# A change to a kernel

A Trainium2 kernel in raw Bass. Each change is traced through the code before it is run; then its result is given, and at the end why.

## The inputs

From the reference program:

~~~python
D_MODEL = 2048
BATCH = 1
SEQ = 256
DEPTH = 1
DEC_BATCH = 8
DEC_SEQ = 8
PAST_LEN = 1024
PAGE_SIZE = 128
HEAD_DIM = 64
A_HEADS = 16
A_PATTERNS = ((128, 1), (512, 4), (2048, 16))
A_WIN = max(w for w, _ in A_PATTERNS)
B_HEADS = 16
B_KV_HEADS = 2
B_GROUP = B_HEADS // B_KV_HEADS
B_WIN = 128
A_WIDTH = A_HEADS * HEAD_DIM
B_WIDTH = B_HEADS * HEAD_DIM
B_KV_WIDTH = B_KV_HEADS * HEAD_DIM
MIX_WIDTH = A_WIDTH + B_WIDTH
IN_WIDTH = 3 * A_WIDTH + B_WIDTH + 2 * B_KV_WIDTH
ATTN_SCALE = HEAD_DIM ** -0.5
N_BUCKETS = 32
MAX_EXACT = N_BUCKETS // 2
MAX_DISTANCE = A_WIN
MEM_LEN = 256
MEM_HEADS = 4
MEM_HEAD_DIM = 128
MEM_WIDTH = MEM_HEADS * MEM_HEAD_DIM
PEER_HEADS = 8
PEER_NKEYS = 128
PEER_EXPERTS = PEER_NKEYS * PEER_NKEYS
PEER_DKEY = 256
PEER_TOPK = 16
TOKEN_BLOCK = 128
BLK = 128
EPS = 1e-6
kernel_name = "hybrid_dilated_swa_peer_decoder_step"
~~~

The reference program's inputs, by name, type and shape:

~~~text
x_prompt: float32 [1, 256, 2048]
x_sample: float32 [8, 8, 2048]
cache_a_k: float32 [1, 8, 1024, 16, 64]
cache_a_v: float32 [1, 8, 1024, 16, 64]
cache_b_k: float32 [1, 8, 128, 2, 64]
cache_b_v: float32 [1, 8, 128, 2, 64]
cache_mem_k: float32 [1, 8, 256, 4, 128]
cache_mem_v: float32 [1, 8, 256, 4, 128]
mem_prompt: float32 [1, 256, 2048]
ln_mix: float32 [1, 2048]
w_in: float32 [1, 2048, 4352]
ln_a_out: float32 [1, 1024]
ln_b_out: float32 [1, 1024]
w_out: float32 [1, 2048, 2048]
b_sinks: float32 [1, 16]
rel_bias: float32 [32, 32]
ln_cross: float32 [1, 2048]
ln_mem: float32 [1, 2048]
w_cq: float32 [1, 2048, 512]
w_ckv: float32 [1, 2048, 1024]
w_co: float32 [1, 512, 2048]
ln_ffn: float32 [1, 2048]
w_pq: float32 [1, 2048, 2048]
sub_keys_1: float32 [1, 128, 128]
sub_keys_2: float32 [1, 128, 128]
expert_u: float32 [1, 16384, 2048]
expert_v: float32 [1, 16384, 2048]
ln_final: float32 [2048]
~~~

## The kernel

This version passes the check below. Parts that the changes do not touch are left out, as marked.

~~~python
import math
from contextlib import ExitStack
import numpy as np
import concourse.bass as bass
from concourse import mybir
F32 = mybir.dt.float32
U32 = mybir.dt.uint32
ALU = mybir.AluOpType
ACT = mybir.ActivationFunctionType
AX_X = mybir.AxisListType.X
P = 128
D = 2048
KT = D // P
NP_TOK, NS_TOK = 256, 64
NT = NP_TOK + NS_TOK
REQ, QPR = 8, 8
# ... lines 17 to 19 left out
MEM, MEM_HEADS, MEM_DH = 256, 4, 128
# ... lines 21 to 23 left out
T_QA, T_KA, T_QB, T_KB, T_VA, T_VB, T_IN = 0, 8, 16, 24, 25, 33, 34
# ... lines 25 to 30 left out
C_IN, C_OUT, C_CQ, C_CO, C_PQ = 8, 42, 58, 62, 66
WR_N = 4
PH, PK, NKEY = 8, 16, 128
SLOTS = PH * PK
W_IN, W_OUT = 8, 42
URING, VRING = 3, 4
FEW = 16
REST = NT - P
DENSE = REST - FEW
NCH = NKEY
UB = 4
EXPS, TAIL = 64, 80
TURN = 92
MAP_LO, MAP_HI = 100, 124
MAPS = DENSE // 4
ROWS = SLOTS + FEW
ROWS_AHEAD = 50
ROWS_BEFORE = 141
def rows_with(c):
    return 2 if c % 3 == 0 else 1
DOTS_DONE = next(c for c in range(MAP_LO, MAP_HI) if sum(rows_with(i) for i in range(MAP_LO, c + 1)) >= ROWS - ROWS_BEFORE)
FEW_OUT = 96
FIRST_TILE, THE_REST = 0, 1
COLS = (slice(0, P), slice(P, NT))
WIDTH = (P, REST)
# ... lines 56 to 64 stand in the diff
    return stage, g, f // 4 if stage == "co" else f
STREAM = list(dict.fromkeys(weights_of(tile) for tile in TILES))
POS = {chunk: C_OUT + i for i, chunk in enumerate(STREAM)}
FREED = {weights_of(tile): DONE[tile] for tile in TILES}
IN_WALL = {"out": C_OUT, "cq": C_CQ, "co": C_CO, "pq": C_PQ}
C_END = C_OUT + len(STREAM)
def slot_at(pos):
    return (pos - C_OUT) % WR_N
def arrivals(pos):
    return 16 * ((C_OUT + WR_N - 1 - slot_at(pos)) // WR_N + (pos - C_OUT) // WR_N + 1)
OUT_WITH = {0: ((0, 1), (2,), (3, 4)), 1: ((5,), (6, 7), (8, 9)), 2: ((10,), (11, 12), (13, 14)), 3: ((15,), (), ())}
def out_with(n):
    return OUT_WITH[n] if n in OUT_WITH else ((), (), ())
W_END = W_OUT + len(TILES)
W_U, W_V = W_END, W_END + NCH
GROUPS = [(0, 0, 1), (0, 1, 1), (0, 2, 2), (0, 4, 2), (0, 6, 2), (2, 0, 2), (2, 2, 2), (1, 0, 2), (1, 2, 2), (1, 4, 2), (1, 6, 2)]
OF_FIRST, OF_SAMPLE = 5, 7
LAST_OF = {0: OF_FIRST, 2: OF_SAMPLE, 1: len(GROUPS)}
EXP_OF = {0: 1, 2: 2, 1: 3}
HEADS_OF = {0: PH, 1: PH, 2: PH // 2}
# ... lines 85 to 91 left out
def build(nc, d):
    with ExitStack() as ctx:
# ... lines 94 to 101 left out
        BIG = region("BIG", NCH * DENSE + (URING + 2) * D)
        OT = BIG[:, 0:KT * NT]
        QK = BIG[:, 5120:16000]
# ... lines 105 to 132 left out
        def norm_room(at, n):
            sq_g = BIG[:, at:at + 4 * n].rearrange("p (r t) -> p r t", r=4)
            acc_g = BIG[:, at + 4 * n:at + 6 * n].rearrange("p (r t) -> p r t", r=2)
            return sq_g, acc_g, BIG[:, at + 6 * n:at + 8 * n], BIG[:, at + 8 * n:at + 10 * n]
        sq2, acc2, rms2, rs2 = zip(norm_room(16832, P), norm_room(18112, REST))
        sq_own = [BIG[:, 32256 + k * P:32384 + k * P] if k < 4 else HT[:, 1392 + k * P:1520 + k * P] for k in range(KT)]
        sq_rest = [BIG[:, 24576 + k * REST:24576 + (k + 1) * REST] for k in range(KT)]
        h_own = [QK[:, (T_QA if k < 8 else T_QB - 8) * NT + k * NT:][:, 0:P] for k in range(KT)]
# ... lines 141 to 168 left out
        probsT_c = [BIG[:, at:at + 512].rearrange("p (b c) -> p b c", b=2) for at in (16000, 10240)]
# ... lines 170 to 174 left out
        vm = [BIG[:, at:at + 1024] for at in (4096, 13440, 22528, 23552)]
        qp_first = [BIG[:, at + f % 8 * P:at + (f % 8 + 1) * P] for at, lo in ((6656, 0), (16832, 8)) for f in range(lo, lo + 8)]
# ... lines 177 to 182 left out
        qp = BIG[:, 0:KT * P].rearrange("p (f t) -> p f t", f=KT)
        qs = BIG[:, KT * P:KT * REST].rearrange("p (v z a t) -> p v z a t", v=PH // 2, z=2, a=2)
        sc = [BIG[:, 14784:16832], BIG[:, 16832:18880], BIG[:, 18880:19904]]
        tk = BIG[:, 20032:22336]
        top_v = tk[:, 0:256].rearrange("p (h z k) -> p h z k", h=PH, z=2)
        top_i = tk[:, 256:512].bitcast(U32).rearrange("p (h z k) -> p h z k", h=PH, z=2)
        top_f = tk[:, 512:768].rearrange("p (h z k) -> p h z k", h=PH, z=2)
        best = tk[:, 768:896].rearrange("p (h k) -> p h k", h=PH)
        pos = tk[:, 896:1024].bitcast(U32).rearrange("p (h k) -> p h k", h=PH)
# ... lines 192 to 194 left out
        gexp = [tk[:, 1664 + t * P:1792 + t * P].rearrange("p (h k) -> p h k", h=PH)[:, 0:HEADS_OF[t], :] for t in range(3)]
# ... lines 196 to 203 left out
        pick = VB[:, 3 * ROWS + 3 * DENSE:3 * ROWS + 3 * DENSE + FEW]
        exp_f = [[tk[:, 2048:2176], tk[:, 2176:2304]], [hole[0], hole[1]], [hole[3][:, 0:64], hole[4][:, 0:64]]]
        turned = [VB[:, 3 * ROWS + z * DENSE:3 * ROWS + (z + 1) * DENSE] for z in range(3)]
        late = sub_keys[:, 0:DENSE]
        hot = [[HT[:, (8 * z + 4 * b) * NT:(8 * z + 4 * b + 4) * NT].rearrange("p (j t) -> p j t", t=NT)[:, :, 0:P] for b in range(2)] for z in range(2)]
        junk, g_row = HT[:, 0:D], HT[:, D:2 * D]
        sq_f = BIG[:, 0:KT * REST].rearrange("p (r t) -> p r t", r=KT)
        rms_f, rs_f = VB[:, 3 * ROWS:3 * ROWS + REST], VB[:, 3 * ROWS + REST:3 * ROWS + 2 * REST]
        XT_by = XT[:, :].rearrange("p (k t) -> p k t", t=NT)
        HT_by = HT[:, :].rearrange("p (k t) -> p k t", t=NT)
        x_tok = XT_by[:, :, 0:P]
        def rows_of(x):
            return x.rearrange("p (k c) -> p k c", k=KT)
        low = ctx.enter_context(nc.psum_tensor("low", [P, 2048], F32))[:, :]
        big = ctx.enter_context(nc.psum_tensor("big", [P, 2048], F32))[:, :]
        bank = [half[:, i * 512:(i + 1) * 512] for half in (low, big) for i in range(4)]
        GROUP, CROSS, FFN = 0, 1, 2
        def tile_out(stage, g, f):
            if g == FIRST_TILE:
# ... lines 223 to 229 stand in the diff
        LAST_ORDER = (*range(8, KT), *range(8))
        final_sum = bank[4][:, 0:REST]
        u_out = [bank[r][:, 0:DENSE] for r in range(UB)]
        v_all = [bank[k // 2][:, (k % 2) * REST:(k % 2 + 1) * REST] for k in range(KT)]
        s_const, s_x, s_tab = sem("consts_in"), sem("x_in"), sem("tables_in")
        s_memx = [sem(f"mem_in{i}") for i in range(4)]
        s_mask, s_kb, s_vb = sem("mask_in"), sem("kb_in"), sem("vb_in")
        s_w = [sem(f"chunk_in{i}") for i in range(WR_N)]
        s_used = sem("chunk_used")
        s_eps = sem("eps_set")
        s_sq, s_sqadd, s_ss = sem("squares"), sem("squares_added"), sem("square_sums")
        s_rms, s_rs, s_h = sem("rms"), sem("inv_rms"), sem("normed")
        s_ev = sem("evacuated")
        s_memout, s_memev = sem("mem_out"), sem("mem_kept")
        s_memcol, s_memrc, s_memrs = sem("mem_sum_columns"), sem("mem_rms_columns"), sem("mem_inverses")
        s_bias, s_biasev = sem("bias_ready"), sem("bias_kept")
        s_vt, s_vtev = sem("values_turned"), sem("values_kept")
        s_padz = sem("rows_zero")
        s_S, s_max, s_exp, s_nrm = sem("p_scores"), sem("p_max"), sem("p_exp"), sem("p_normed")
# ... lines 249 to 264 left out
        s_xadd, s_qev, s_pev = both("stream_added"), both("cross_queries"), both("peer_queries")
# ... lines 266 to 269 left out
        s_xt, s_ht = sem("tile0_turned"), sem("tile0_rows")
        s_grow = sem("gain_row_in")
        s_sc, s_scev = sem("k_scores"), sem("k_scores_kept")
# ... lines 273 to 303 left out
        KEPT = {v: i + 1 for i, v in enumerate((0, 1, 2, 3, 5, 4, 6, 7, 9, 8))}
# ... lines 305 to 313 left out
        def _(sp):
            def mem_part(i):
                part = slice(i * 4 * MEM, (i + 1) * 4 * MEM)
                sp.dma_start(mem_x[:, part], d["memT"][:, part]).then_inc(s_memx[i], 16)
# ... lines 318 to 331 left out
            with sp.Fori(0, 8) as i:
                for r in range(WR_N):
                    sp.wait_ge(s_used, i * WR_N + (C_IN + r - WR_N + 1))
                    sp.dma_start(WR[:, r * D:(r + 1) * D], d["wall"][bass.ds(i * WR_N + (C_IN + r), 1)].rearrange("o p w -> (o p) w")).then_inc(s_w[r], 16)
                    for name in ("ka", "va"):
                        src = d[name + "_flat"][bass.ds(i * WR_N + r, 1)].rearrange("o p w -> (o p) w")
                        dst = d[name + "_out"][bass.ds(i * WR_N + r, 1)].rearrange("o p w -> (o p) w")
                        sp.dma_start(dst, src).then_inc(s_copy, 16)
# ... lines 340 to 342 left out
            sp.wait_ge(s_ev, T_IN)
            sp.dma_start(d["kaT_new"], QK[:, T_KA * NT:T_QB * NT]).then_inc(s_attout, 16)
            sp.dma_start(d["kbT_new"], QK[:, T_KB * NT:T_VA * NT]).then_inc(s_attout, 16)
            sp.wait_ge(s_vtev, 9)
            sp.dma_start(d["v_new"], VT_flat[:, 0:2 * VW]).then_inc(s_attout, 16)
            sp.dma_start(d["v_new_s"], VT_flat[0:NS_TOK, 2 * VW:3 * VW]).then_inc(s_attout, 16)
            sp.wait_ge(s_kb, 16)
            sp.dma_start(d["kb_out"], HT[:, 4080:5104]).then_inc(s_attout, 16)
            sp.wait_ge(s_vb, 16)
            sp.dma_start(d["vb_out"], VB[:, :]).then_inc(s_attout, 16)
            def mem_keys(g):
                sp.dma_start(km.rearrange("p (n w) -> p n w", n=4), d["kmT"][4 * g:4 * g + 4].rearrange("n p w -> p n w")).then_inc(s_km[g], 16)
            def mem_values(g):
                for n in range(4):
                    sp.dma_start(vm[n], d["vm"][4 * g + n]).then_inc(s_vm[g], 16)
            for chunk in STREAM:
                pos, (stage, g, f) = POS[chunk], chunk
                before = pos - WR_N
                if before == POS["out", 1, 15]:
# ... lines 362 to 371 stand in the diff
                    sp.wait_ge(s_max, (4, 8, HEADS, HEADS)[pos - C_OUT])
                else:
                    sp.wait_ge(s_used, FREED[STREAM[before - C_OUT]])
                slot = slot_at(pos)
                sp.dma_start(WR[:, slot * D:(slot + 1) * D], d["wall"][IN_WALL[stage] + f]).then_inc(s_w[slot], 16)
            for table, first in (("uT", W_U), ("vC", W_V)):
                with sp.Fori(0, NCH // WR_N) as i:
                    for r in range(WR_N):
                        slot = slot_at(C_END + r)
                        sp.wait_ge(s_used, i * WR_N + (first + r - WR_N + 1))
                        sp.dma_start(WR[:, slot * D:(slot + 1) * D], d[table][bass.ds(i * WR_N + r, 1)].rearrange("o p w -> (o p) w")).then_inc(s_w[slot], 16)
            sp.wait_ge(s_y, 1)
            sp.dma_start(d["y_first"], h_tok).then_inc(s_out, 16)
            for q in range(4):
                sp.wait_ge(s_y, 1 + 4 * (q + 1))
                sp.dma_start(d["y_rest"][:, q * 4 * REST:(q + 1) * 4 * REST].rearrange("p (k t) -> p k t", t=REST), XT_by[:, 4 * q:4 * q + 4, P:NT]).then_inc(s_out, 16)
            sp.wait_ge(s_copy, 2 * 32 * 16)
            sp.wait_ge(s_attout, 6 * 16)
            sp.wait_ge(s_memout, 2 * 16)
            sp.wait_ge(s_out, 5 * 16)
        @block.gpsimd
        def _(pool):
# ... lines 394 to 410 left out
            for n in range(1, REQ + 1):
                if n < REQ:
                    for at, j in enumerate(KEY_ORDER):
                        pool.wait_ge(s_krused, 8 * (n - 1) + at + 1)
# ... lines 415 to 419 left out
            for n in range(ROWS):
                if n < SLOTS:
                    c = next(c for c, (t, h, k) in enumerate(GROUPS) if t == 0 and h <= n // PK < h + k)
                    pool.wait_ge(s_idx, c + 1)
                else:
                    pool.wait_ge(s_few, 16 * PH)
# ... lines 426 to 435 left out
        def _(act):
# ... lines 437 to 454 left out
            def square(g, u, k):
                before = 16 * (u - 1) + k - 4
                if before >= 0:
                    act.wait_ge(s_gadd[g], before + 1)
                if u == CROSS:
                    act.wait_ge(s_xadd[g], k + 1)
                if u == FFN:
                    act.wait_ge(s_xadd[g], KT + k + 1)
                nc.scalar.activation(sq2[g][:, k % 4], XT[:, k * NT:(k + 1) * NT][:, COLS[g]], ACT.Square).then_inc(s_gsq[g], 1)
# ... lines 464 to 468 left out
            def root(g, u):
# ... lines 470 to 472 left out
                n, parts = WIDTH[g], 2 if u == GROUP else 1
# ... lines 474 to 482 left out
            for n in range(2):
                act.wait_ge(s_used, W_IN)
                act.wait_ge(s_memrs, 2)
                nc.scalar.activation(mem_v[:, n * 512:(n + 1) * 512], bank[4 + n], ACT.Copy, scale=mem_rs_col[:, 2 * n:2 * n + 1]).then_inc(s_memev, 1)
# ... lines 487 to 489 left out
            for n in range(9):
# ... lines 491 to 495 left out
                nc.scalar.activation(VT[0:m, t, q * 512:q * 512 + w], bank[3 + n % 2][0:m, 0:w], ACT.Copy).then_inc(s_vtev, 1)
            def exp_p(p):
                pb, b = probs_p[:, p % 2], 16 * (p % 2)
                act.wait_ge(s_max, p + 1)
                for s in range(2):
                    for q, (lo, hi) in enumerate(((0, 256), (256, 384))):
# ... lines 502 to 508 left out
            def turned_p(p):
                for s in range(2):
# ... lines 511 to 513 left out
                    nc.scalar.activation(probsT_p[:, s, :], bank[s][:, 0:384], ACT.Copy).then_inc(s_Tev, 1)
# ... lines 515 to 531 left out
            def turned_c(v):
                act.wait_ge(s_cT, v + 1)
                if v - 2 in V_REQ:
                    act.wait_ge(s_cV, V_REQ.index(v - 2) + 1)
                elif v >= 2:
                    act.wait_ge(s_cO, KEPT[v - 2])
                nc.scalar.activation(probsT_of(v), turn_out(v), ACT.Copy).then_inc(s_cTev, 1)
            for n in range(REQ):
# ... lines 540 to 545 left out
                if n == 3:
                    square(FIRST_TILE, CROSS, 15)
                    root(FIRST_TILE, CROSS)
# ... lines 549 to 552 left out
                nc.scalar.activation(pT_a[0:NEWK, 0:P], bank[2][0:NEWK, 0:P], ACT.Copy)
                nc.scalar.activation(pT_a[:, P:384], bank[2][:, P:384], ACT.Copy).then_inc(s_sTev, 1)
                act.wait_ge(s_sT, 3 * n + 2)
                nc.scalar.activation(pT_a[:, 384:896], bank[3][:, 0:512], ACT.Copy).then_inc(s_sTev, 1)
                act.wait_ge(s_sT, 3 * n + 3)
                nc.scalar.activation(pT_b[:, 0:P], bank[7][:, 256:384], ACT.Copy)
                nc.scalar.activation(pT_b[0:NEWK, P:2 * P], bank[7][0:NEWK, 384:512], ACT.Copy).then_inc(s_sTev, 1)
                if n in (5, 6):
                    turned_c(2 * (n - 5))
                    turned_c(2 * (n - 5) + 1)
                for part in out_with(n) if n < 3 else ():
                    for f in part:
                        square(FIRST_TILE, CROSS, f)
            for k in range(4):
                square(FIRST_TILE, FFN, k)
            act.wait_ge(s_sPev, 4 * REQ)
            for k in range(12):
                square(FIRST_TILE, FFN, 4 + k)
                rest_square(k)
            root(FIRST_TILE, FFN)
            for k in range(12, KT):
                rest_square(k)
            root(THE_REST, GROUP)
            def keep_query(g, f):
                act.wait_ge(s_used, DONE["pq", g, f])
                src = tile_out("pq", g, f)
# ... lines 579 to 586 stand in the diff
                nc.scalar.activation(sc[t][:, h * 256:(h + n) * 256], key_bank(c)[:, 0:256 * n], ACT.Copy).then_inc(s_scev, 1)
            def keep_rows(i, to, src):
                act.wait_ge(s_xt, i)
                nc.scalar.activation(to, src, ACT.Copy).then_inc(s_ht, 1)
            for f in range(3):
                keep_query(FIRST_TILE, f)
            keep_scores(0)
            keep_query(FIRST_TILE, 3)
            keep_rows(1, h_tok, big)
            square(THE_REST, CROSS, 0)
# ... lines 597 to 613 stand in the diff
                if it >= 1:
                    turned_c(4 + it - 1)
                if 4 + it - 2 in V_REQ:
# ... lines 617 to 635 stand in the diff
                with act.Fori(lo // UB, hi // UB) as i:
                    for r in range(UB):
                        act.wait_ge(s_used, i * UB + (W_U + r + 1))
                        nc.scalar.activation(C[:, bass.ds(i * (UB * DENSE) + r * DENSE, DENSE)], u_out[r], ACT.Gelu).then_inc(s_dev, 1)
            dense_gelu(0, EXPS)
            for t in (0, 2, 1):
                act.wait_ge(s_gx, LAST_OF[t])
                nc.scalar.activation(gexp[t], gexp[t], ACT.Exp).then_inc(s_gxe, 1)
            dense_gelu(EXPS, TAIL)
            act.wait_ge(s_gates, 3)
            for h in range(PH):
                act.dma_start(chosen[FEW * h:FEW * (h + 1), :, SLOTS:ROWS], few_src[:, :, h * PK:(h + 1) * PK]).then_inc(s_few, 16)
            dense_gelu(TAIL, MAP_LO)
            def weigh_hots(g):
                act.wait_ge(s_hot, g + 1)
                for j in range(4):
                    x = hot[0][g % 2][:, j]
                    nc.scalar.activation(x, x, ACT.Copy, scale=turned[2][:, 4 * g + j:4 * g + j + 1]).then_inc(s_weighed, 1)
            weigh_hots(0)
            weigh_hots(1)
            for c in range(MAP_LO, NCH):
                for g in maps_of(c):
# ... lines 658 to 660 left out
                    src = bank[4 + g % 4].rearrange("p (t c) -> p c t", t=4)[:, c:NCH, :]
                    nc.scalar.activation(C_by[:, c:NCH, 4 * g:4 * g + 4], src, ACT.Copy).then_inc(s_gcp, 1)
# ... lines 663 to 679 left out
            for at, k in enumerate(LAST_ORDER):
                act.wait_ge(s_fx, at + 1)
                nc.scalar.activation(sq_f[:, at, :], XT_by[:, k, P:NT], ACT.Square).then_inc(s_fsq, 1)
# ... lines 683 to 685 left out
        def _(dve):
# ... lines 687 to 719 left out
            def group_inverse(g, u):
                w = (2 if u == GROUP else 1) * WIDTH[g]
# ... lines 722 to 724 left out
            def group_norm(g, u, k):
                x, gain = ((OT, G_AB), (XT, G_CROSS), (XT, G_FFN))[u]
                at = WIDTH[g] if u == GROUP and k >= 8 else 0
                out = h_own[k] if u == CROSS and g == FIRST_TILE else (OT if u == GROUP else HT)[:, k * NT:(k + 1) * NT][:, COLS[g]]
                nc.vector.scalar_tensor_tensor(out=out, in0=x[:, k * NT:(k + 1) * NT][:, COLS[g]],
                                               scalar=gain[:, k:k + 1], in1=rs2[g][:, at:at + WIDTH[g]], op0=ALU.mult, op1=ALU.mult).then_inc(s_gh[g], 1)
            def add_to_stream(g, u, k):
                stage = "out" if u == CROSS else "co"
                dve.wait_ge(s_used, DONE[stage, g, k])
                x = XT[:, k * NT:(k + 1) * NT][:, COLS[g]]
                nc.vector.tensor_tensor(x, x, tile_out(stage, g, k), ALU.add).then_inc(s_xadd[g], 1)
# ... lines 736 to 833 left out
            def pads(n):
# ... lines 835 to 841 left out
                for s in range(2):
                    rows = slice(64 * s, 64 * s + 64)
# ... lines 844 to 864 left out
            def pair_s(n):
# ... lines 866 to 875 left out
                for s in range(2):
                    rows = slice(64 * s, 64 * s + 64)
                    ins = nc.vector.tensor_scalar(o_pair[rows, 64:128], bank[7][rows, 64 * s:64 * s + 64], stat[rows, b + 6:b + 7], None, ALU.mult)
                ins.then_inc(s_sOev, 1)
            def keep_s(n):
                dve.wait_ge(s_sP, n + 1)
                t0 = NP_TOK + QPR * n
                for m in range(2):
                    for s in range(2):
                        dst = OT[64 * s:64 * s + 64, m * 8 * NT:(m + 1) * 8 * NT].rearrange("p (j t) -> p j t", t=NT)[:, :, t0:t0 + QPR]
                        if m == 0:
                            src = bank[7][0:64, 128:256].rearrange("p (j a q) -> p j a q", a=2, q=QPR)[:, :, s, :]
                        else:
                            src = bank[7][64:128, 128 + 64 * s:192 + 64 * s].rearrange("p (j q) -> p j q", q=QPR)
                        nc.vector.tensor_copy(dst, src).then_inc(s_sPev, 1)
# ... lines 891 to 896 left out
            def keep_cross_query(g, f):
                dve.wait_ge(s_used, DONE["cq", g, f])
                nc.vector.tensor_copy(qc[g][:, f, :], tile_out("cq", g, f)).then_inc(s_qev[g], 1)
            def pads_c(r):
                if r:
                    dve.wait_ge(s_cS, V_REQ[0] + 1)
                for h in range(4):
                    dst = qpad_c[:, :, h, QPR * h:QPR * (h + 1)]
                    src = qc[1][:, h, P + 32 * r:P + 32 * r + 32].rearrange("p (n q) -> p n q", q=QPR)
                    nc.vector.tensor_copy(dst, src).then_inc(s_cpad, 1)
# ... lines 907 to 922 left out
            def out_requests(r):
                dve.wait_ge(s_cO, KEPT[V_REQ[r]])
                for h in range(4):
                    src = bank[5][:, 0:P].rearrange("p (n h q) -> p n h q", n=4, h=4)[:, :, h, :]
                    dst = oc[1][:, h, P + 32 * r:P + 32 * r + 32].rearrange("p (n q) -> p n q", q=QPR)
                    ins = nc.vector.tensor_copy(dst, src)
# ... lines 929 to 934 left out
            for n in range(REQ):
# ... lines 936 to 938 left out
                for f in before_scores:
                    add_to_stream(FIRST_TILE, CROSS, f)
# ... lines 941 to 950 left out
                if n == 3:
                    group_square(FIRST_TILE, CROSS, 14)
                    group_square(FIRST_TILE, CROSS, 15)
# ... lines 954 to 958 left out
                for f in (*with_scores, *with_turn):
                    add_to_stream(FIRST_TILE, CROSS, f)
                if n < 3:
                    for f in range(max(5 * n - 1, 0), 5 * n + 4):
                        group_square(FIRST_TILE, CROSS, f)
                if n == 3:
                    group_inverse(FIRST_TILE, CROSS)
                    for k in range(KT):
                        group_norm(FIRST_TILE, CROSS, k)
# ... lines 968 to 987 left out
            group_inverse(THE_REST, GROUP)
            for k in range(KT):
                group_norm(THE_REST, GROUP, k)
            def top_k(src, values, indices, n):
                for half in range(2):
                    o = slice(8 * half, 8 * half + 8)
                    for x in range(n):
                        ins = nc.vector.max(values(x)[:, o], src(x))
                    link(ins)
                    for x in range(n):
                        ins = nc.vector.max_index(indices(x)[:, o], values(x)[:, o], src(x))
                    link(ins)
                    if half == 0:
                        for x in range(n):
                            ins = nc.vector.match_replace(src(x), values(x)[:, o], src(x), -3e38)
                        link(ins)
            pos_flat = pos.rearrange("p h k -> p (h k)")
            def sub_keys_of(c):
                t, h, n = GROUPS[c]
                dve.wait_ge(s_scev, c + 1)
                top_k(lambda x: sc[t][:, (2 * h + x) * P:(2 * h + x + 1) * P], lambda x: top_v[:, h + x // 2, x % 2, :], lambda x: top_i[:, h + x // 2, x % 2, :], 2 * n)
            def sums_of(c):
                t, h, n = GROUPS[c]
                hs, mine = slice(h, h + n), slice(h * 256, (h + n) * 256)
# ... lines 1012 to 1016 left out
                e = slice(h * PK, (h + n) * PK)
                at = [slice(z * SLOTS + h * PK, z * SLOTS + (h + n) * PK) for z in range(2)]
                nc.vector.tensor_scalar(pos_i[:, at[0]], pos_flat[:, e], 4, None, ALU.logical_shift_right)
                link(nc.vector.tensor_scalar(pos_i[:, at[1]], pos_flat[:, e], 15, None, ALU.bitwise_and))
                for z in range(2):
                    ins = nc.vector.tensor_copy(pos_f[:, at[z]], pos_i[:, at[z]])
                link(ins)
            def experts_of(c):
                t, h, n = GROUPS[c]
                hs, mine = slice(h, h + n), slice(h * 256, (h + n) * 256)
                e = slice(h * PK, (h + n) * PK)
                at = [slice(z * SLOTS + h * PK, z * SLOTS + (h + n) * PK) for z in range(2)]
                oh = sc[t][:, mine].rearrange("p (s i) -> p s i", i=PK)
                oh4 = sc[t][:, mine].rearrange("p (h k i) -> p h k i", h=n, k=PK)
                for z in range(2):
                    link(nc.vector.tensor_tensor(oh, pos_f[:, at[z]].unsqueeze(2).broadcast_to([P, n * PK, PK]), iota16.unsqueeze(1).broadcast_to([P, n * PK, PK]), ALU.is_equal))
# ... lines 1033 to 1055 left out
                    nc.vector.scalar_tensor_tensor(out=h_few, in0=row, scalar=weight, in1=h_few, op0=ALU.mult, op1=ALU.add).then_inc(s_vsum, 1)
                else:
                    nc.vector.scalar_tensor_tensor(out=x_tok, in0=rows_of(row), scalar=weight, in1=x_tok, op0=ALU.mult, op1=ALU.add).then_inc(s_vsum, 1)
            def choose_part(c, part):
                (sub_keys_of, sums_of, experts_of)[part](c)
            later = [(c, part) for c in range(3, len(GROUPS)) for part in range(3)]
            row = [0]
            def next_row():
                u_dot(row[0])
                row[0] += 1
            for part in range(3):
                choose_part(0, part)
            for k in range(KT):
                add_to_stream(THE_REST, CROSS, k)
                group_square(THE_REST, CROSS, k)
                if k == 0:
                    nc.vector.memset(BIG[:, 11264:11776], 0.0)
                    for h in range(4):
                        nc.vector.tensor_scalar(own_head[:, h, :], ident, is_head[:, h:h + 1], None, ALU.mult)
                    link(nc.vector.tensor_reduce(pick, ident.rearrange("p (h t) -> p t h", t=FEW), AX_X, ALU.add))
# ... lines 1076 to 1084 stand in the diff
            group_inverse(THE_REST, CROSS)
            for k in range(KT):
                group_norm(THE_REST, CROSS, k)
            for f in range(4):
                keep_cross_query(THE_REST, f)
                if f < 3:
                    next_row()
            dve.wait_ge(s_qev[1], 4)
            pads_c(0)
            for it in range(9):
                v = 4 + it
                if 1 <= it <= 6:
                    norm_c(v - 1)
                if it < 6:
                    max_c(v)
                if it == 1:
                    pads_c(1)
                if 4 <= it <= 6:
                    out_c(v - 3)
                if it == 4:
                    out_requests(0)
                next_row()
            out_c(9)
            out_requests(1)
            for k in range(KT):
# ... lines 1110 to 1116 stand in the diff
            for k in range(KT):
# ... lines 1118 to 1123 stand in the diff
                next_row()
            dve.wait_ge(s_ht, 3)
            while row[0] < ROWS_BEFORE:
                n = row[0]
                if n % 3 == 0 and later:
                    choose_part(*later.pop(0))
                    if not later:
                        first = slice(0, FEW)
                        link(nc.vector.scalar_tensor_tensor(out=eidx_f[first], in0=exp_f[1][0][first], scalar=float(NKEY), in1=exp_f[1][1][first], op0=ALU.mult, op1=ALU.add))
                        link(nc.vector.tensor_copy(eidx_few[first], eidx_f[first]))
                if n == ROWS_AHEAD + 3 * 3 * (len(GROUPS) - OF_FIRST) + 2:
                    assert not later
                    for t in (0, 2, 1):
                        weigh(t)
                next_row()
            dve.wait_ge(s_turn, 1)
            dve.wait_ge(s_few, 16 * PH)
            own = P - FEW
            for z in range(3):
                nc.vector.tensor_copy(turned[z][:, 0:own], bank[6][:, z * P + FEW:(z + 1) * P])
# ... lines 1144 to 1153 left out
            def apply_gates(g):
# ... lines 1155 to 1157 left out
                src = bank[4 + g % 4].rearrange("p (t c) -> p c t", t=4)[:, 0:c, :]
                dst = C_by[:, 0:c, 4 * g:4 * g + 4]
                nc.vector.tensor_tensor(dst, dst, src, ALU.mult).then_inc(s_gmul, 1)
# ... lines 1161 to 1167 left out
            for c in range(MAP_LO, NCH):
# ... lines 1169 to 1174 left out
                for _ in range(rows_with(c)):
                    if row[0] < ROWS:
                        next_row()
# ... lines 1178 to 1186 left out
            for at, k in enumerate(LAST_ORDER):
                dve.wait_ge(s_vlast, at // 2 * 2 + 2)
# ... lines 1189 to 1202 left out
        def _(pe):
# ... lines 1204 to 1214 left out
            def own_group_sum(g):
                out, sq_g, n = sum_out(g, GROUP), (sq_own, sq_rest)[g], WIDTH[g]
# ... lines 1217 to 1267 left out
            for n in range(9):
# ... lines 1269 to 1273 left out
                for f in range(nf):
                    src = QK[:, (T_VA + 4 * q + f) * NT + t * P:(T_VA + 4 * q + f) * NT + t * P + m]
                    ins = nc.tensor.transpose(bank[3 + n % 2][0:m, f * P:(f + 1) * P], src, ident)
# ... lines 1277 to 1285 left out
            for n, (g, a, b) in enumerate(((0, 0, 512), (0, 512, USED + WIN), (1, 0, P + WIN))):
# ... lines 1287 to 1293 left out
            def scores_p(p):
# ... lines 1295 to 1298 left out
                for lo, hi, q in ((0, 256, P), (256, 384, 0)):
                    for s in range(2):
                        rows = slice(64 * s, 64 * s + 64)
# ... lines 1302 to 1346 left out
            def turn_s(n):
                pe.wait_ge(s_sexp, 2 * n + 1)
                for b, (a, w) in enumerate(((0, 64), (64, 128), (192, 128), (320, 128), (448, 128), (576, 128), (704, 128))):
# ... lines 1350 to 1362 left out
                else:
                    pe.wait_ge(s_padz, 3)
                for b in range(7):
                    if b:
                        pe.wait_ge(s_vr[b - 1], 16 * (n + 1))
                    for g in range(4):
                        v = VT[:, 2, g * 256:(g + 1) * 256] if b == 0 else vr[b - 1][:, g * 256:(g + 1) * 256]
                        ins = mm(bank[4][32 * g:32 * g + 32, 0:256], pT_a[:, b * P + 32 * g:b * P + 32 * g + 32], v, start=(b == 0), stop=(b == 6))
                    if b:
                        ins.then_inc(s_vrused, 1)
                pe.wait_ge(s_sTev, 3 * n + 3)
                mm(bank[7][:, 0:P], pT_b[:, 0:P], vb[:, n, :], start=True, stop=False)
                mm(bank[7][:, 0:P], pT_b[:, P:2 * P], VT[:, 2, 1024:VW], start=False, stop=True).then_inc(s_sO, 1)
            def pair_s(n):
                pe.wait_ge(s_sOev, n + 1)
                if n:
                    pe.wait_ge(s_sPev, 4 * n)
                nc.tensor.transpose(bank[7][:, 128:256], o_pair, ident).then_inc(s_sP, 1)
            def arrived(stage, g, f):
# ... lines 1382 to 1391 stand in the diff
                if f >= 2 + g:
                    pe.wait_ge(s_xadd[g], f - 1 - g)
                wide("out", g, f, OT, 0)
            def cq_tile(g, f):
                if f < 2:
                    pe.wait_ge(s_xadd[g], KT)
                else:
                    pe.wait_ge(s_qev[g], f - 1)
                wide("cq", g, f, HT, KT)
            def co_tile(g, f):
                if f < 2 + g:
                    pe.wait_ge(s_cOev, V_ALL if g else V_REQ[0])
                else:
                    pe.wait_ge(s_xadd[g], KT + f - 1 - g)
                at = arrived("co", g, f) + f % 4 * 512
                for k in range(4):
# ... lines 1408 to 1417 stand in the diff
                    pe.wait_ge(s_cOev, KEPT[v - 2])
                elif v >= V_REQ[0] + 2:
                    pe.wait_ge(s_cexp, v - 1)
                o = score_out(v)
                if v in V_REQ:
                    r = V_REQ.index(v)
                    pe.wait_ge(s_km[r], 16)
                    pe.wait_ge(s_cpad, 4 * r + 4)
                    for h in range(4):
                        for n in range(4):
                            ins = mm(o[32 * n:32 * n + 32, :], qpad_c[:, n, h, :], km[:, (4 * n + h) * MEM:(4 * n + h + 1) * MEM], start=(h == 0), stop=(h == 3))
                    ins.then_inc(s_cS, 1)
                else:
                    h = HEAD_OF[v]
                    q = qc[0][:, h, :] if v < V_REQ[0] else qc[1][:, h, 0:P]
                    mm(o, q, km_p[:, h * MEM:(h + 1) * MEM]).then_inc(s_cS, 1)
            def turn_c(v):
                pe.wait_ge(s_cnrm, v + 1)
                if v > V_REQ[0]:
# ... lines 1437 to 1440 left out
            def values_c(v):
                pe.wait_ge(s_cTev, v + 1)
                pT = probsT_of(v)
                if v in V_REQ:
                    r = V_REQ.index(v)
# ... lines 1446 to 1466 left out
            for n in range(REQ):
                before_scores, with_scores, with_turn = out_with(n)
                for f in before_scores:
                    out_tile(FIRST_TILE, f)
# ... lines 1471 to 1484 left out
                for f in with_scores:
                    out_tile(FIRST_TILE, f)
                if n == 3:
                    group_sum(FIRST_TILE, CROSS)
# ... lines 1489 to 1492 left out
                for f in with_turn:
                    out_tile(FIRST_TILE, f)
# ... lines 1495 to 1512 left out
            own_group_sum(THE_REST)
# ... lines 1514 to 1517 left out
            def key_scores(c):
                t, h, n = GROUPS[c]
                pe.wait_ge(s_pev[min(t, 1)], 2 * (h + n) if t == 0 else KT)
                for x in range(2 * n):
                    f = 2 * h + x
                    if t == 0:
                        q = qp_first[f]
                    else:
                        q = qs[:, f // 2, f % 2].rearrange("p a t -> p (a t)") if t == 2 else qp[:, f, :]
                    ins = mm(key_bank(c)[:, x * P:(x + 1) * P], q, sub_keys[:, (x % 2) * NKEY:(x % 2 + 1) * NKEY])
                ins.then_inc(s_sc, 1)
            pe.wait_ge(s_grms[1], GROUP + 1)
            for f in range(3):
                pq_tile(0, f)
            key_scores(0)
            pq_tile(0, 3)
            pe.wait_ge(s_scev, 1)
            pe.wait_ge(s_sPev, 4 * REQ)
            turn_rows(HT, NT)
            pe.wait_ge(s_sTev, 3 * REQ)
            out_tile(1, 0)
            pe.wait_ge(s_ht, 1)
            turn_rows(XT, NT)
# ... lines 1541 to 1561 stand in the diff
                    scores_c(4 + it)
                if it >= 2:
                    values_c(4 + it - 2)
                if 4 + it - 3 in V_REQ:
# ... lines 1566 to 1589 stand in the diff
            def slot_of(r):
                return slot_at(C_END + r)
            def dense_u(r, k):
                return mm(u_out[r], WR[:, slot_of(r) * D + k * P:slot_of(r) * D + (k + 1) * P], HT[:, k * NT + P + FEW:(k + 1) * NT], start=(k == 0), stop=(k == KT - 1))
            for r in range(UB):
                stream_wait(pe, C_END + r)
                if r < 2:
                    pe.wait_ge(s_scev, OF_FIRST + r + 1)
                for k in range(KT):
                    ins = dense_u(r, k)
                ins.then_inc(s_used, 1)
            def u_chunks(lo, hi):
                with pe.Fori(lo // UB, hi // UB) as i:
                    for r in range(UB):
                        pe.wait_ge(s_w[slot_of(r)], i * 16 + arrivals(C_END + r))
                        pe.wait_ge(s_dev, i * UB + (r + 1 - UB))
                        for k in range(KT):
                            ins = dense_u(r, k)
                        ins.then_inc(s_used, 1)
            u_chunks(UB, TURN)
            pe.wait_ge(s_scev, len(GROUPS))
            pe.wait_ge(s_gates, 3)
            for z, x in enumerate((exp_f[1][0], exp_f[1][1], gate[1])):
                nc.tensor.transpose(bank[6][:, z * P:(z + 1) * P], x, ident)
            for z, x in enumerate((exp_f[2][0], exp_f[2][1], gate[2])):
                mm(bank[7][0:64, z * 64:(z + 1) * 64], x[0:64, :], ident[0:64, 0:64])
            for z, x in enumerate((exp_f[2][0], exp_f[2][1], gate[2])):
# ... lines 1617 to 1639 left out
            def dense_v(r, c, first=False, last=False):
                coefs = C[:, c:c + DENSE] if isinstance(c, int) else C[:, bass.ds(c, DENSE)]
                for k in LAST_ORDER:
                    if first and k in (0, 2, 4, 6):
                        pe.wait_ge(s_dev, NCH - UB + k // 2 + 1)
                    ins = mm(v_all[k][:, FEW:REST], WR[:, slot_of(r) * D + k * P:slot_of(r) * D + (k + 1) * P], coefs, start=(first and k % 2 == 0), stop=last)
# ... lines 1646 to 1670 left out
            for at in range(KT):
                pe.wait_ge(s_fsq, at + 1)
                ins = mm(final_sum, ones, sq_f[:, at, :], start=(at == 0), stop=(at == KT - 1))
# ... lines 1674 to 1693 left out
def kernel(**inputs):
# ... lines 1695 to 1701 left out
    at = np.arange(512).reshape(32, 2, 8)
    key_order = np.concatenate([at[:, 1].ravel(), at[:, 0].ravel(), np.arange(512, PAST)])
# ... lines 1704 to 1723 left out
        np.eye(P, dtype=f32), np.ones((P, P), f32), *gains, np.broadcast_to(sinks, (P, HEADS)),
# ... lines 1725 to 1764 left out
    outs = {
        "y_first": (P, D), "y_rest": (P, KT * REST), "ka_out": (32, 256, 1024), "va_out": (32, 256, 1024), "kaT_new": (P, 8 * NT), "kbT_new": (P, NT),
# ... lines 1767 to 1777 left out
    y = np.concatenate([o["y_first"], o["y_rest"].reshape(P, KT, REST).transpose(2, 1, 0).reshape(REST, D)])
# ... lines 1779 to 1796 left out
~~~

## The check

Each version is built for the chip and then run in the instruction-level simulator with its race detector on. The run must end, and the outputs must be finite and agree with the reference within bounds. A version can fail by a data race, a semaphore race, a deadlock, NaN or inf, wrong values, a read of memory that it has not written, or a refusal by the build. The simulator fills memory that was never written with NaN and refuses most reads of bytes that still belong to an earlier tile.

## Change 1, to the kernel above

~~~diff
--- before.py
+++ after.py
@@ -56,9 +56,9 @@
 def tiles_of(stage, g, lo, hi):
     return [(stage, g, f) for f in range(lo, hi)]
 TILES = (tiles_of("out", 0, 0, 16) + tiles_of("cq", 0, 0, 4) + tiles_of("co", 0, 0, 16) + tiles_of("pq", 0, 0, 4)
-         + tiles_of("out", 1, 0, 9) + tiles_of("pq", 0, 4, 8) + tiles_of("out", 1, 9, 16) + tiles_of("pq", 0, 8, 10)
-         + tiles_of("cq", 1, 0, 4) + tiles_of("pq", 0, 10, 14) + tiles_of("co", 1, 0, 16) + tiles_of("pq", 0, 14, 16)
-         + tiles_of("pq", 1, 0, 16))
+         + tiles_of("out", 1, 0, 16) + tiles_of("pq", 0, 4, 6) + tiles_of("cq", 1, 0, 4) + tiles_of("pq", 0, 6, 8)
+         + tiles_of("co", 1, 0, 16) + tiles_of("pq", 1, 8, 16) + tiles_of("pq", 1, 0, 8))
+BOTH_ORDER = (*range(8, 16), *range(8))
 DONE = {tile: W_OUT + i + 1 for i, tile in enumerate(TILES)}
 def weights_of(tile):
     stage, g, f = tile
@@ -223,7 +223,7 @@
                 at = f % 2 if stage == "pq" else 5 + f % 2
             else:
                 at = (2, 3, 7)[f % 3] if stage in ("out", "co") else 2 + f % 2
-            return bank[at][:, 0:WIDTH[g]]
+            return bank[at][:, 0:NT if stage == "pq" and g == THE_REST and f >= 8 else WIDTH[g]]
         def sum_out(g, u):
             n = (2 if u == GROUP else 1) * WIDTH[g]
             return bank[1 if g == THE_REST and u == GROUP else 5][:, 0:n]
@@ -362,10 +362,10 @@
                     sp.wait_ge(s_used, FREED["out", 1, 15])
                     mem_keys(0)
                     mem_values(0)
-                if before == POS["pq", 0, 10]:
+                if before == POS["pq", 0, 6]:
                     sp.wait_ge(s_cS, V_REQ[0] + 1)
                     mem_keys(1)
-                if before == POS["pq", 0, 12]:
+                if before == POS["pq", 0, 7]:
                     sp.wait_ge(s_cV, 1)
                     mem_values(1)
                 if before < C_OUT:
@@ -579,8 +579,11 @@
                 if g == FIRST_TILE:
                     nc.scalar.activation(qp_first[f], src, ACT.Copy).then_inc(s_pev[0], 1)
                 else:
-                    nc.scalar.activation(qp[:, f, :], src[:, 0:P], ACT.Copy)
-                    nc.scalar.activation(qs[:, f // 2 % (PH // 2), f % 2, f // PH, :], src[:, P:REST], ACT.Copy).then_inc(s_pev[1], 1)
+                    at = P if f >= 8 else 0
+                    if f >= 8:
+                        nc.scalar.activation(qp_first[f], src[:, 0:P], ACT.Copy).then_inc(s_pev[0], 1)
+                    nc.scalar.activation(qp[:, f, :], src[:, at:at + P], ACT.Copy)
+                    nc.scalar.activation(qs[:, f // 2 % (PH // 2), f % 2, f // PH, :], src[:, at + P:at + REST], ACT.Copy).then_inc(s_pev[1], 1)
             def keep_scores(c):
                 t, h, n = GROUPS[c]
                 act.wait_ge(s_sc, c + 1)
@@ -597,17 +600,11 @@
             keep_rows(2, x_tok, rows_of(big))
             square(THE_REST, CROSS, 1)
             keep_scores(1)
-            for k in range(2, 9):
+            for k in range(2, KT):
                 square(THE_REST, CROSS, k)
-            for f in range(4, 8):
-                keep_query(FIRST_TILE, f)
-            for k in range(9, KT):
-                square(THE_REST, CROSS, k)
-                if k == 9:
-                    keep_scores(2)
-            keep_query(FIRST_TILE, 8)
+            keep_query(FIRST_TILE, 4)
             root(THE_REST, CROSS)
-            keep_query(FIRST_TILE, 9)
+            keep_query(FIRST_TILE, 5)
             for it in range(7):
                 if it < 6:
                     exp_c(4 + it)
@@ -617,19 +614,20 @@
                     r = V_REQ.index(4 + it - 2)
                     act.wait_ge(s_cV, r + 1)
                     nc.scalar.activation(o_req, bank[5], ACT.Copy).then_inc(s_cVev, 1)
-                if it < 4:
-                    keep_query(FIRST_TILE, 10 + it)
-            keep_scores(3)
+                if it < 2:
+                    keep_query(FIRST_TILE, 6 + it)
+            keep_scores(2)
             for k in range(KT):
                 square(THE_REST, FFN, k)
-            keep_query(FIRST_TILE, 14)
             root(THE_REST, FFN)
-            keep_query(FIRST_TILE, 15)
-            keep_scores(4)
-            for f in range(KT):
+            for i, f in enumerate(BOTH_ORDER):
                 keep_query(THE_REST, f)
-                if f == 1:
+                if i == 1:
                     keep_rows(3, h_few, big)
+                if i == 4:
+                    keep_scores(3)
+                if i == 8:
+                    keep_scores(4)
             for c in range(OF_FIRST, len(GROUPS)):
                 keep_scores(c)
             def dense_gelu(lo, hi):
@@ -1076,9 +1074,7 @@
                     dve.wait_ge(s_ht, 1)
                 if 1 <= k <= 3:
                     choose_part(1, k - 1)
-                if 10 <= k <= 12:
-                    choose_part(2, k - 10)
-                if k < 9 or k in (13, 14):
+                if k < 15:
                     next_row()
                 if k in (6, 8):
                     next_row()
@@ -1110,7 +1106,7 @@
                 add_to_stream(THE_REST, FFN, k)
                 if k:
                     group_square(THE_REST, FFN, k - 1)
-                if k in (3, 6, 9, 12):
+                if k == 8:
                     next_row()
             group_square(THE_REST, FFN, KT - 1)
             group_inverse(THE_REST, FFN)
@@ -1118,6 +1114,9 @@
                 group_norm(THE_REST, FFN, k)
             dve.wait_ge(s_gh[1], 3 * KT)
             nc.vector.tensor_copy(h_few.rearrange("p (k h t) -> p k h t", k=KT, h=PH), HT_by[:, :, P:P + FEW].unsqueeze(2).broadcast_to([P, KT, PH, FEW])).then_inc(s_rep, 1)
+            for part in range(3):
+                choose_part(2, part)
+                next_row()
             while row[0] < ROWS_AHEAD:
                 if row[0] % 3 == 0 and later[0][0] < OF_FIRST:
                     choose_part(*later.pop(0))
@@ -1382,10 +1381,11 @@
                 return stream_wait(pe, POS[weights_of((stage, g, f))])
             def wide(stage, g, f, x, normed):
                 at = arrived(stage, g, f)
+                cols = slice(0, NT) if stage == "pq" and g == THE_REST and f >= 8 else COLS[g]
                 for k in range(KT):
-                    if f == 0:
+                    if f == (8 if stage == "pq" and g == THE_REST else 0):
                         pe.wait_ge(s_gh[g], normed + k + 1)
-                    h = h_own[k] if stage == "cq" and g == FIRST_TILE else x[:, k * NT:(k + 1) * NT][:, COLS[g]]
+                    h = h_own[k] if stage == "cq" and g == FIRST_TILE else x[:, k * NT:(k + 1) * NT][:, cols]
                     ins = mm(tile_out(stage, g, f), WR[:, at + k * P:at + (k + 1) * P], h, start=(k == 0), stop=(k == KT - 1))
                 ins.then_inc(s_used, 1)
             def out_tile(g, f):
@@ -1408,10 +1408,11 @@
                     ins = mm(tile_out("co", g, f), WR[:, at + k * P:at + (k + 1) * P], oc[g][:, k, :], start=(k == 0), stop=(k == 3))
                 ins.then_inc(s_used, 1)
             def pq_tile(g, f):
-                if f < 2:
+                i = BOTH_ORDER.index(f) if g == THE_REST else f
+                if i < 2:
                     pe.wait_ge(s_xadd[g], 2 * KT)
                 else:
-                    pe.wait_ge(s_pev[g], f - 1)
+                    pe.wait_ge(s_pev[g], i - 1)
                 wide("pq", g, f, HT, 2 * KT)
             def scores_c(v):
                 if V_FIRST + 2 <= v < V_REQ[0]:
@@ -1541,21 +1542,15 @@
             out_tile(1, 1)
             pe.wait_ge(s_ht, 2)
             key_scores(1)
-            for f in range(2, 9):
+            for f in range(2, KT):
                 out_tile(1, f)
-            for f in range(4, 8):
-                pq_tile(0, f)
-            out_tile(1, 9)
-            key_scores(2)
-            for f in range(10, KT):
-                out_tile(1, f)
-            pq_tile(0, 8)
+            pq_tile(0, 4)
             group_sum(THE_REST, CROSS)
-            pq_tile(0, 9)
+            pq_tile(0, 5)
             for f in range(4):
                 cq_tile(1, f)
             pe.wait_ge(s_qev[1], 4)
-            pe.wait_ge(s_scev, 3)
+            pe.wait_ge(s_scev, 2)
             pe.wait_ge(s_grms[1], CROSS + 1)
             for it in range(8):
                 if it < 6:
@@ -1566,24 +1561,26 @@
                     own_values_c(V_REQ.index(4 + it - 3))
                 if 1 <= it <= 6:
                     turn_c(4 + it - 1)
-                if it < 4:
-                    pq_tile(0, 10 + it)
+                if it < 2:
+                    pq_tile(0, 6 + it)
             pe.wait_ge(s_cexp, V_ALL)
-            key_scores(3)
+            key_scores(2)
             for f in range(KT):
                 co_tile(1, f)
-            pq_tile(0, 14)
             group_sum(THE_REST, FFN)
-            pq_tile(0, 15)
-            key_scores(4)
-            for f in range(KT):
+            for i, f in enumerate(BOTH_ORDER):
                 pq_tile(1, f)
-                if f == 1:
+                if i == 1:
                     pe.wait_ge(s_rep, 1)
                     pe.wait_ge(s_grms[1], FFN + 1)
-                    pe.wait_ge(s_scev, OF_FIRST)
+                    pe.wait_ge(s_scev, 3)
                     pe.wait_ge(s_cTev, V_ALL)
                     turn_rows(h_few, P)
+                if i == 4:
+                    pe.wait_ge(s_ht, 3)
+                    key_scores(3)
+                if i == 8:
+                    key_scores(4)
             pe.wait_ge(s_ht, 3)
             for c in range(OF_FIRST, len(GROUPS)):
                 key_scores(c)
~~~

### Trace

1. The diff in order.
 - `TILES` is reordered and `BOTH_ORDER` is new; `DONE`, `STREAM`, `POS`, `W_END` follow.
 - `tile_out` gives pq tiles of THE_REST with f >= 8 a width of NT = 320.
 - SP loads mem keys and values 1 at pq 6 and pq 7.
 - `keep_query` makes three copies for f >= 8 (`qp_first`, `qp`, `qs`) and increments both `s_pev`.
 - ACT moves keep_query 4..7 and keep_scores 2..4.
 - DVE moves choose_part(2) and changes the places of `next_row`.
 - PE gets the new `wide` columns, `pq_tile` index, tile order and `s_scev` thresholds (3 to 2, OF_FIRST to 3), and a wait on `s_ht` 3.

2. Is the PE order that of `TILES`? PE runs out(1,0..15), pq(0,4), pq(0,5), cq(1,0..3), pq(0,6) at it=0, pq(0,7) at it=1, co(1,0..15), then pq(1) in `BOTH_ORDER`. The list is 16+4+16+4+16+2+4+2+16+8+8 = 96 tiles in that same order, so every `DONE` value names its tile.

3. Weight ring: STREAM has 16+4+4+4+16+2+4+2+4+16 = 72 chunks, against 80 before. Both are multiples of 4, so `slot_at(C_END)` = 0 still. W_U = 42+96 = 138. The first U load waits for `s_used` >= 138-3 = 135, and `DONE["pq",1,4]` = 42+92+1 = 135, the last user of slot 0. Exact.

4. Can SP hang on the moved memory loads? Offsets in STREAM: cq1 at 46..49, pq(0,6) at 50, pq(0,7) at 51, co1 at 52..55. Offset 54 has before = 50: `sp.wait_ge(s_cS, V_REQ[0] + 1)`. The order in `KEPT` and pads_c(1) at it=1 point to V_REQ = (4, 8), so this is scores_c(4), at it=0. Keys 1 are then issued, needed by scores_c(8) at it=4. Offset 55 waits for `s_cV` 1, met by values_c(4) at it=2, and values 1 are needed at it=6. The `FREED` waits in between are pq(0,6) at it=0 and pq(0,7) at it=1. No cycle.

5. `s_pev` counts. pq(0,4) waits for 3 with 4 to come; pq(0,7) waits for 6. key_scores(2) waits for 2*(2+2) = 8: queries 0..7 are all kept. key_scores(3) wants 12: i=0..3 brings f=8..11. key_scores(4) wants 16: i=4..7 brings f=12..15. Both lie after enough tiles, and ACT's keep_scores(3) follows keep_query i=4, as on PE. For tile 1, i=2 waits for `s_pev[1]` 1, the last of the three copies of i=0 from the same bank. Banks 2 and 3 alternate in `BOTH_ORDER` too: 8,9,...,15,0,1.

6. Is the 320-wide product legal and does it read written data? 320 fp32 is 1280 bytes, inside a 2 KiB bank. Columns 0:P of HT are tile 0's FFN norm; pq_tile(0,0) waited for them on `s_gh[0]`. Tile 1's columns are waited for at f == 8, which is now its first tile. THE_REST's CROSS and FFN norms write only `COLS[1]`. `junk` and `g_row` also lie in HT, yet their names sit beside the final norm; a write there during pq would also break tile 1's HT columns, which dense_u still reads. `hot` takes columns 0:P but belongs to the map phase. The body of u_dot is left out.

7. `keep_query` slices: f >= 8 gives src[0:128] to `qp_first`, src[128:256] to `qp`, src[256:320] to `qs`, 64 wide. For f < 8 the width is 192: 0:128 and 128:192. Both fit.

8. Does `qp_first[8..15]` at 16832..17856 meet anyone? It overlaps tile 0's norm room, done long before, and sc[1] from 16832. keep_scores(7) is the first to write sc[1], and PE issues key_scores(7) after key_scores(3) and (4), matmuls completing in program order. sq2[1] begins at 18112. Clear.

9. `qp_first[4..7]` at 7168..7680 now lives across cross attention until key_scores(2). Could km or the probabilities lie there? Printed: vm at 4096, 13440, 22528, 23552; probsT_c at 16000 and 10240; the pad memset at 11264. None touches 7168..7680. km, qc and oc are in left-out lines, so this stays an open risk without a printed fault.

10. Banks of the key scores. `key_bank` is left out. key_scores(2) takes the place that key_scores(3) had, behind `pe.wait_ge(s_cexp, V_ALL)`. Is `pe.wait_ge(s_scev, 3)` enough before turn_rows(h_few)? Only scores 0..2 have been issued by then. Scores 3 come after `s_ht` 3, which frees `big`. Between scores 3 and 4, tile i=8 waits for `s_pev[1]` 7, so keep_query i=6 is done; it stands behind keep_scores(3) in ACT's strict FIFO. Scores 5 follow tile i=15, which waits for 14, past keep_scores(4).

11. Cycle over `s_ht` 3? DVE writes h_few and signals `s_rep` before choose_part(2). PE turns rows after i=1; ACT's keep_rows(3) stands after i=1. choose_part(2) needs `s_scev` 3, given before ACT's FFN squares. choose_part(3) needs 4, given at i=4, with no DVE result needed in between. No cycle.

12. Row counts. 15 (k < 15) + 2 + 3 + 9 + 1 = 30 rows before choose_part(2). Gathers of rows 16..31 need group 1, chosen at k=1..3. Then part 0 and row 30, part 1 and row 31, part 2 and row 32: row 32 is the first to need `s_idx` 3, which part 2 supplies. The count is 33. The while loop picks at 33, 36, 39, 42, 45, 48: six parts, exactly groups 3 and 4, below 50. Eighteen parts remain, from 51 to 102, so `assert not later` at n = 106 holds. Row 64 needs group 3, done by then.

13. Does sc[0] suffer from the later group 2? It uses 15296..15808, outside probsT_c at 16000. Group 3 uses 15808..16320, now written after all cross values. Both are clean.

14. Every printed count and order closes. The riskiest access is key_scores(2) reading `qp_first[4..7]` after cross attention, where the value is closed by the wait for `s_pev[0]` 8 and the region by the printed addresses only in part. The 320-wide HT read is closed by the `f == 8` wait and tile 0's earlier wait. The forecast is a pass, with a residual chance of a race or wrong values in hidden overlaps.

Verdict before the run: it passes the check (chance of passing: 77 in 100).

### Result

The version passed the check. It also gave the right result on a Trainium2 chip.

## Why change 1 passed

A near version deadlocked:

~~~text
DeadlockException: Deadlock detected!
simulate(): machine quiescent with 55 timeline(s) still parked — deadlock:
  core 0 I-10005: parked on SemWait { wait: SyncWait { sync_type: semaphore, id: 226, ant_name: Some("dense_gelu"), wait_mode: sem_ge_reg, wait_value: None, wait_reg: Some("PE_tmp_10002") }, receive_overhead_ns: 29 }
  core 0 I-11588: parked on SemWait { wait: SyncWait { sync_type: semaphore, id: 114, ant_name: Some("chunk_used"), wait_mode: sem_ge_reg, wait_value: None, wait_reg: Some("SP_tmp_326") }, receive_overhead_ns: 0 }
[cut]
~~~

From that version to this one:

~~~diff
--- before.py
+++ after.py
@@ -1107,5 +1107,5 @@
                 if k:
                     group_square(THE_REST, FFN, k - 1)
-                if k in (6, 12):
+                if k == 8:
                     next_row()
             group_square(THE_REST, FFN, KT - 1)
~~~

The tightest point is on DVE, where `next_row()` calls surround the late `choose_part(2, part)`.

Pool gathers row n only after `pool.wait_ge(s_idx, c + 1)`. Row 32 has `n // PK` = 2, so it belongs to group 2, `(0, 2, 2)`, and needs `s_idx` 3. The order therefore has to finish part 2 of group 2 before DVE takes row 32.

Rows taken before the new loop number 15 (`k < 15`) + 2 (`k in (6, 8)`) + 3 + 9 + 1 (`k == 8`) = 30. Part 0 is followed by row 30, part 1 by row 31, part 2 by row 32. No row is spare.

The near version had `k in (6, 12)`, hence 31 rows. Part 0 is followed by row 31 and part 1 by row 32. DVE then waits for a row that Pool may not gather until DVE reaches part 2.

The message fits. PE is parked on `dense_gelu` and SP on `chunk_used`. Likely ACT stands at `act.wait_ge(s_gx, LAST_OF[t])`, starved by DVE. The DVE and Pool entries are not in the shown part.

The rule comes from the code's waits.

The trace in hindsight. The forecast was right. Step 12 decided it: its 30, then rows 30, 31 and 32 after the three parts, recounts correctly, as do its six and eighteen later parts. It did not remark that one more early row would hang the kernel, and step 14 named `key_scores(2)` as the riskiest access instead.

Step 12 rests on the left-out body of `u_dot` and on where `s_idx` is raised. Step 4 infers `V_REQ` from `KEPT`, step 9 leaves km, qc and oc open, and step 10 lacks `key_bank`. The pass leaves no checker fault in those regions, and the chip run gave the right result.

To carry over. When row work is moved around the step that chooses those rows on one in-order queue, count the rows taken before each part and confirm that the first row of the new group comes after its last part.
